# A change to a kernel

A Trainium2 kernel in Tile. Each change is traced through the code before it is run; then its result is given, and at the end why.

## The inputs

From the reference program:

~~~python
D_MODEL = 1024
BATCH = 1
SEQ = 256
DEPTH = 2
GRID_W = 64
CTX_LEN = 256
ATTN_HEADS = 4
ATTN_HEAD_DIM = 64
ATTN_V_DIM = 2 * ATTN_HEAD_DIM
ATTN_WIDTH = ATTN_HEADS * ATTN_V_DIM
QK_WIDTH = ATTN_HEADS * 2 * ATTN_HEAD_DIM
POOL_WINDOWS = (2, 4, 8, 16)
POOL_WIDTH = D_MODEL // 4
POOL_GROUP = POOL_WIDTH // len(POOL_WINDOWS)
CONV_WIDTH = D_MODEL // 4
CONV_KERNEL = 31
CONV_PAD = CONV_KERNEL // 2
MIX_WIDTH = ATTN_WIDTH + POOL_WIDTH + CONV_WIDTH
IN_WIDTH = 2 * QK_WIDTH + ATTN_WIDTH + POOL_WIDTH + 2 * CONV_WIDTH
SPLITS = (QK_WIDTH, 2 * QK_WIDTH, 2 * QK_WIDTH + ATTN_WIDTH,
          2 * QK_WIDTH + ATTN_WIDTH + POOL_WIDTH,
          2 * QK_WIDTH + ATTN_WIDTH + POOL_WIDTH + CONV_WIDTH)
FFN_HIDDEN = ((8 * D_MODEL + 3 * 256 - 1) // (3 * 256)) * 256
ROPE_THETA = 10000.0
EPS = 1e-6
BLOCK_Q = 128
HEAD_DIM = 64
MLA_HEADS = D_MODEL // 2 // HEAD_DIM
MLA_NOPE = 64
MLA_ROPE = 32
MLA_QK = MLA_NOPE + MLA_ROPE
MLA_V = HEAD_DIM
Q_BLOCK = 128
def setup_inputs(seed=0):
    out = dict(first_inputs(seed))
    for name, value in second_inputs(seed + 1).items():
        if name != "x":
            out[name + "_2"] = value
    return out
def setup_inputs(seed=0):
    import zlib
    import numpy as np
    out = dict(_drawn_inputs(seed))
    spreads = {}
    factors = {'norm1_g': 6.968,
     'q_norm_g': 8.0,
     'k_norm_g': 8.0,
     'lambda_q1': 4.4,
     'lambda_k1': 7.047,
     'subln_g': 7.154,
     'pool_scale': 8.0,
     'conv_dw_b': 8.0,
     'conv_ln_g': 8.0,
     'conv_ln_b': 8.0,
     'norm2_g': 5.604,
     'attn_norm_2': 6.51,
     'g_cq_2': 8.0,
     'g_ckv_2': 8.0,
     'g_mla_q_2': 8.0,
     'g_mla_k_2': 8.0,
     'g_dil_q_2': 8.0,
     'g_dil_k_2': 8.0,
     'ffn_norm_2': 2.938,
     'conv_b_2': 6.028,
     'lambda_q2': 8.0}
    for name, (base, spread) in spreads.items():
        noise = np.random.default_rng([zlib.crc32(name.encode()), seed]).standard_normal(out[name].shape)
        drawn = base * np.exp(spread * noise) if base else spread * noise
        out[name] = __import__('jax').numpy.asarray(drawn.astype(out[name].dtype))
    for name, factor in factors.items():
        out[name] = (out[name] * factor).astype(out[name].dtype)
    return out
~~~

## The kernel

This version passes the check below. Parts that the changes do not touch are left out, as marked.

~~~python
import math
from contextlib import ExitStack, nullcontext
import numpy as np
import concourse.bass as bass
import concourse.tile as tile
from concourse import mybir
F32 = mybir.dt.float32
F32R = mybir.dt.float32r
BF16 = mybir.dt.bfloat16
I32 = mybir.dt.int32
AF = mybir.ActivationFunctionType
ALU = mybir.AluOpType
AX = mybir.AxisListType
PSUM = mybir.MemoryType.PSUM if hasattr(mybir, "MemoryType") else bass.MemoryType.PSUM
DRAM = bass.MemoryType.DRAM
P = 128
D = 1024
KD = D // P
SEQ = 256
DEPTH = 2
GRID_W = 64
H1, HD = 4, 64
FF = 2816
NF = FF // P
EPS = 1e-6
CONV_K = 31
CPAD = CONV_K // 2
MH, MQK, MNOPE, MROPE = 8, 96, 64, 32
QL, KVL = 384, 256
DH = 8
THETA = 10000.0
MAGIC = float(0x5F3759DF)
RND = float(1.5 * 2 ** 23)
NEG = -1.0e30
LAG = 2
TAPS = 1.4
C_ID, C_COS, C_SIN, C_INVF, C_SELC, C_SELB, NCONST = 0, 128, 256, 384, 400, 402, 402 + 256
def _bucket(rel):
    nb, n = 16, np.abs(rel)
    max_exact = nb // 2
    large = max_exact + (
        np.log(np.maximum(n, 1).astype(np.float32) / np.float32(max_exact)) / np.float32(math.log(1024 / max_exact))
        * np.float32(nb - max_exact)
    ).astype(np.int32)
    large = np.minimum(large, nb - 1)
    return (rel > 0).astype(np.int32) * nb + np.where(n < max_exact, n, large)
# ... lines 47 to 81 left out
class _Kernel:
    def __init__(self, ctx, tc, io, out):
# ... lines 84 to 87 left out
        pool = lambda name, bufs, **kw: ctx.enter_context(tc.tile_pool(name=name, bufs=bufs, **kw))
# ... lines 89 to 104 left out
    def nm(self, s):
        self.n += 1
        return f"{s}{self.n}"
    def A8(self, shape, dt=F32):
        return self.big.tile(shape, dt, tag="A8", name=self.nm("a8_"))
    def S4(self, shape, dt=F32):
        return self.s4.tile(shape, dt, tag="S4", name=self.nm("s4_"))
    def S2(self, shape, dt=F32):
        return self.s2.tile(shape, dt, tag="S2", name=self.nm("s2_"))
    def sm(self, n, dt=F32):
        assert n <= 32
        t = self.small.tile([P, 32], dt, tag="sm", name=self.nm("sm_"))
        return t[:, :n]
    def bank(self, pool="aux"):
        return getattr(self, pool).tile([P, 512], F32, tag=pool, name=self.nm(f"{pool}_"))
    def dma(self, dst, src):
        last = self.last
        with self.tc.issue_after(last) if last is not None else nullcontext():
            i = self.nc.sync.dma_start(dst, src)
        self.last = getattr(i, "ins", i)
    def mm(self, o, lhsT, rhs, start=True, stop=True):
        self.nc.tensor.matmul(o, lhsT, rhs, start=start, stop=stop)
    def rstd(self, ss, n, inv_d):
        g = self.nc.gpsimd
        v, y = self.sm(n), self.sm(n)
        g.tensor_scalar(v, ss, float(inv_d), EPS, op0=ALU.mult, op1=ALU.add)
        g.tensor_tensor(y, v, self.mhalf[:, :n], op=ALU.pow)
        return y
    def rstd8(self, ss, n, inv_d, extra=1.0):
        v_ = self.nc.vector
        v, y, a = self.sm(n), self.sm(n), self.sm(n)
        v_.tensor_scalar(v, ss, float(inv_d), EPS, op0=ALU.mult, op1=ALU.add)
        v_.tensor_scalar(y.bitcast(I32), v.bitcast(I32), -0.5, MAGIC, op0=ALU.mult, op1=ALU.add)
        for it in range(3):
            v_.scalar_tensor_tensor(a, y, -0.5, y, op0=ALU.mult, op1=ALU.mult)
            v_.tensor_mul(a, a, v)
            v_.scalar_tensor_tensor(y, a, 1.5, y, op0=ALU.add, op1=ALU.mult)
        if extra != 1.0:
            v_.tensor_scalar(y, y, float(extra), None, op0=ALU.mult)
        return y
    def pop(self, n=1):
        for _ in range(min(n, len(self.later))):
            self.later.pop(0)()
    def flush(self):
        self.pop(len(self.later))
    def load(self, view, a, b):
        n = a * b
        raw = self.wraw.tile([P, 1024], F32, tag="raw", name=self.nm("raw_"))
        self.dma(raw[:, :n].rearrange("p (a b) -> p a b", a=a), view)
        return raw
    def piece(self, view, a, b):
        nc = self.nc
        n = a * b
        raw = self.load(view, a, b)
        hl = self.whl.tile([P, 2, 1024], F32R, tag="hl", name=self.nm("hl_"))
        nc.scalar.copy(hl[:, 0, :n], raw[:, :n])
        nc.vector.tensor_sub(hl[:, 1, :n], raw[:, :n], hl[:, 0, :n].bitcast(F32))
        hi = hl[:, 0, :n].rearrange("p (a b) -> p a b", a=a)
        lo = hl[:, 1, :n].rearrange("p (a b) -> p a b", a=a)
        return hi, lo
    def wview(self, w, k0, nk, c0, c1):
        return w[k0 * P:(k0 + nk) * P, c0:c1].rearrange("(k p) c -> p k c", p=P)
    def dense(self, stat, nk, w, c0, c1, toks, evac, splits=None, kpp=None, early=False):
        n = c1 - c0
        splits = splits or [(0, n)]
        kpp = kpp or max(1, 1024 // n)
        banks = {(t, j): self.bank("acc") for t in toks for j in range(len(splits))}
        for k0 in range(0, nk, kpp):
            kn = min(kpp, nk - k0)
            hi, lo = self.piece(self.wview(w, k0, kn, c0, c1), kn, n)
            for t in toks:
                for kk in range(kn):
                    k = k0 + kk
                    for j, (s0, s1) in enumerate(splits):
                        o = banks[t, j][:, :s1 - s0]
                        self.mm(o, stat(0, k, t), hi[:, kk, s0:s1], start=(k == 0), stop=False)
                        self.mm(o, stat(0, k, t), lo[:, kk, s0:s1], start=False, stop=False)
                        self.mm(o, stat(1, k, t), hi[:, kk, s0:s1], start=False, stop=(k == nk - 1))
                if early and k0 == 0:
                    self.flush()
                if k0 + kn == nk:
                    for j, (s0, s1) in enumerate(splits):
                        evac(t, j, banks[t, j][:, :s1 - s0])
            if k0 + kn < nk:
                self.pop(-(-len(self.later) * kpp // (nk - k0 - kn)))
            yield
    def transpose4(self, srcs, rows=P):
        b = self.bank()
        for j, s in enumerate(srcs):
            self.nc.tensor.transpose(b[:rows, j * P:(j + 1) * P], s, self.ident)
        return b[:rows, :len(srcs) * P].rearrange("p (j t) -> p j t", t=P)
    def setup(self):
        nc, io = self.nc, self.io
        km = self.cst.tile([P, NCONST], F32, tag="km", name="km")
# ... lines 199 to 208 left out
        self.mean_w = self.cst.tile([P, P], F32, tag="mean_w", name="mean_w")
        nc.gpsimd.memset(self.mean_w, 1.0 / 256.0)
        self.mean_c = self.mean_w[:, 0:1]
        self.ones = self.cst.tile([P, P], F32, tag="ones", name="ones")
        nc.gpsimd.memset(self.ones, 1.0)
        self.mhalf = self.cst.tile([P, 32], F32, tag="mhalf", name="mhalf")
# ... lines 215 to 222 left out
        self.cs = self.cst.tile([P, KD, 4], F32R, tag="cs", name="cs")
        self.csf = self.cst.tile([P, KD, 2], F32, tag="csf", name="csf")
# ... lines 225 to 228 left out
    def columns(self, items, tag):
        nc = self.nc
        n = max(r + ap.shape[0] for r, ap, _ in items)
        rows = self.setp.tile([n, P], F32, tag=f"rows{tag[:3]}", name=self.nm("rows"))
# ... lines 233 to 236 left out
        def turn():
            b = self.bank()
            nc.tensor.transpose(b[:, :n], rows, self.ident[:n, :n])
            cols = self.lay.tile([P, n], F32, tag=tag, name=self.nm(tag))
            nc.vector.tensor_copy(cols, b[:, :n])
            return cols
        return turn
    def ada_bias(self, l, part, dst):
        self.dma(dst, self.io["b_mod"][l:l + 1, part * D:(part + 1) * D].partition_broadcast(P))
# ... lines 246 to 275 left out
    def ada_sums(self, l, part, streams):
        accs = {s: self.S4([P, D]) for s in streams}
        for k in range(KD):
            raw = self.load(self.wview(self.io["w_mod"][l], k, 1, part * D, (part + 1) * D), 1, D)
            for s in streams:
                c = self.csf[:, k, s:s + 1]
                if k == 0:
                    self.nc.vector.tensor_scalar(accs[s], raw, c, None, op0=ALU.mult)
                else:
                    self.nc.vector.scalar_tensor_tensor(accs[s], raw, c, accs[s], op0=ALU.mult, op1=ALU.add)
            yield
        self._accs = accs
    def rows_to_cols(self, dst, bcol):
        rows, sel = self._rows
        for n in range(2):
            b = self.bank()
            for j in range(4):
                self.mm(b[:, 2 * j:2 * j + 2], rows[n][:, j * P:(j + 1) * P], sel)
            self.nc.vector.tensor_tensor(
                dst[:, 4 * n:4 * n + 4, :], b[:, 0:8].rearrange("p (k s) -> p k s", s=2),
                bcol[:, 4 * n:4 * n + 4].unsqueeze(2).to_broadcast([P, 4, 2]), op=ALU.add)
    def sums_to_cols(self, dst, bcol):
        for s, acc in self._accs.items():
            b = self.bank()
            for j in range(KD):
                self.mm(b[:, j:j + 1], acc[:, j * P:(j + 1) * P], self.ones[:, 0:1])
            self.nc.vector.tensor_add(dst[:, :, s], b[:, 0:KD], bcol)
    def rows_to_gates(self, gates):
        rows, _ = self._rows
        for n in range(2):
            for s, g in enumerate(gates):
                b = self.bank()
                self.mm(b, self.selb[s], rows[n])
                self.nc.vector.tensor_add(g[:, n * 512:(n + 1) * 512], g[:, n * 512:(n + 1) * 512], b)
    def sums_to_gates(self, gates):
        for s, acc in self._accs.items():
            for n in range(2):
                b = self.bank()
                self.mm(b, self.ones, acc[:, n * 512:(n + 1) * 512])
                self.nc.vector.tensor_add(
                    gates[s][:, n * 512:(n + 1) * 512], gates[s][:, n * 512:(n + 1) * 512], b)
    def gate(self, l, part, slot):
        g = self.gatep.tile([P, D], F32, tag=f"gate{slot}", name=self.nm("gate"), bufs=1)
        self.ada_bias(l, part, g)
        return g
    def mean_square(self, x, keep=False):
        ss, v, y = self.sm(2), self.sm(1), self.sm(1)
        if keep:
            y = self.lay.tile([P, 1], F32, tag=self.nm("rs"), name=self.nm("rs"))
        g = self.nc.gpsimd
        for h in range(2):
            junk = self.junkp.tile([P, 512], BF16, tag="junk", name=self.nm("jk"))
            self.nc.scalar.activation(
                junk, x[:, h * 512:(h + 1) * 512], AF.Square, scale=D ** -0.5, accum_out=ss[:, h:h + 1])
        g.tensor_scalar(v, ss[:, 0:1], ss[:, 1:2], EPS, op0=ALU.add, op1=ALU.add)
        g.tensor_tensor(y, v, self.mhalf[:, :1], op=ALU.pow)
        return y
    def parts(self, T):
        if T > 256:
            return [self.A8([P, 4, T], F32R) for _ in range(2)]
        t = self.A8([P, 2, 4, T], F32R)
        return [t[:, 0], t[:, 1]]
    def norm_out(self, T):
        if T <= 256:
            ts = [self.A8([P, 2, 4, T], F32R) for _ in range(2)]
            return [[t[:, 0], t[:, 1]] for t in ts]
        return [[self.A8([P, 4, T], F32R) for _ in range(2)] for _ in range(2)]
    def norm_front(self, x):
        xs, r = self.S4([P, D]), self.mean_square(x)
        for h in range(2):
            cs = slice(h * 512, (h + 1) * 512)
            self.nc.vector.tensor_scalar(xs[:, cs], x[:, cs], r, None, op0=ALU.mult)
        return xs
# ... lines 349 to 371 left out
    def norm_T(self, res, toks, G, S, out, scaled=True):
        for t in toks:
            self.norm_back(self.norm_front(res(t)) if scaled else res(t), t, G, S, out)
    def norm_step(self, res, G, S, out):
        def done(t):
            xs = self.norm_front(res(t))
            self.later.append(lambda: self.norm_back(xs, t, G, S, out))
        return done
    def ffn_pair(self, hT, T, w, fp, act, split=False):
# ... lines 381 to 388 left out
        def products(dst, h, hi, lo, c0, c1):
            for j in range(2):
                o = dst[j][:, c0:c1]
                for kk in range(4):
                    wh, wl = hi[:, kk, j * P:(j + 1) * P], lo[:, kk, j * P:(j + 1) * P]
                    self.mm(o, wh, hT[0][h][:, kk, c0:c1], start=(h == 0 and kk == 0), stop=False)
                    self.mm(o, wh, hT[1][h][:, kk, c0:c1], start=False, stop=False)
                    self.mm(o, wl, hT[0][h][:, kk, c0:c1], start=False, stop=(h == 1 and kk == 3))
        held = []
        for dst, off in ((g, 0), (u, FF)):
            for h in range(2):
                c0 = off + fp * 256
                hi, lo = self.piece(self.wview(w, 4 * h, 4, c0, c0 + 256), 4, 256)
                if split:
                    products(dst, h, hi, lo, 0, 256)
                    held.append((dst, h, hi, lo))
                    self.flush()
                else:
                    products(dst, h, hi, lo, 0, T)
# ... lines 408 to 413 left out
    def glu(self, T):
        nc = self.nc
        def act(f, g, u, hi, lo):
            th = self.S2([P, T])
            nc.scalar.activation(th, g, AF.Tanh, scale=0.5)
            nc.vector.scalar_tensor_tensor(th, th, 1.0, g, op0=ALU.add, op1=ALU.mult)
            nc.vector.scalar_tensor_tensor(th, th, 0.5, u, op0=ALU.mult, op1=ALU.mult)
            nc.scalar.copy(hi, th)
            nc.vector.tensor_sub(lo, th, hi.bitcast(F32))
        return act
# ... lines 424 to 441 left out
    def ffn_narrow(self, hT, w1, w2, act, evac, done=None):
        acc = [[self.bank("acc") for _ in range(2)] for _ in range(2)]
        def second(fps, hids):
# ... lines 445 to 448 left out
            for t in range(2):
                for n in range(2):
# ... lines 451 to 457 left out
                    if fps[-1] == NF // 2 - 1:
                        evac(t, n, acc[t][n])
                        self.flush()
                if done is not None and fps[-1] == NF // 2 - 1:
                    done(t)
        hids, last = {}, NF // 2 - 1
        for fp in range(NF // 2):
            yield from self.ffn_pair(hT, 256, w1, fp, act)
            hids[fp] = self._hid
            if 0 < fp < last:
# ... lines 468 to 472 left out
    def ffn_wide(self, hT, w1, w2, act, evac, done):
        def second(acc, fps, hids, n, first, last):
            ps = [self.piece(self.wview(w2, 2 * fp, 2, n * 512, (n + 1) * 512), 2, 512) for fp in fps]
            for t in range(4):
# ... lines 477 to 484 left out
                if last:
                    evac(t, n, acc[t])
                    self.flush()
                    if n == 1 and fps[-1] == NF // 2 - 1:
                        done(t)
        for fps in (range(0, 6), range(6, 11)):
            hids, prev = {}, None
            acc = [self.bank("acc") for _ in range(4)]
            for fp in fps:
                yield from self.ffn_pair(hT, 512, w1, fp, act, split=(fp == 0))
                hids[fp] = self._hid
                if prev is not None:
# ... lines 497 to 508 left out
    def setup1(self, l):
# ... lines 510 to 528 left out
        lay = lambda shape, tag: self.lay.tile(
            shape, F32, tag=tag if len(shape) == 4 and shape[1] == 2 or tag == "poolw" else f"{tag}{l}", name=f"{tag}{l}")
        gb = self.setp.tile([P, 6, HD], F32, tag="gb", name=self.nm("gb"))
# ... lines 532 to 538 left out
        S = _Space()
# ... lines 540 to 565 left out
    def modulation(self, S, l, which, gname):
        lay = lambda tag: self.lay.tile([P, 2, KD], F32, tag=f"{tag}{l}{which}", name=f"{tag}{l}{which}")
        G, Sv = lay("G"), lay("S")
        for s in range(2):
            self.nc.vector.scalar_tensor_tensor(
                G[:, s, :], S.mod[:, 2 * which + 1, :, s], 1.0, S.cols[:, S.at[gname]:S.at[gname] + KD],
                op0=ALU.add, op1=ALU.mult)
            self.nc.vector.tensor_copy(Sv[:, s, :], S.mod[:, 2 * which, :, s])
        return (lambda t: G[:, t // 2, :]), (lambda t: Sv[:, t // 2, :])
    def start(self):
# ... lines 576 to 584 left out
        G = self.lay.tile([P, 2, KD], F32, tag="G00", name="G00")
        Sv = self.lay.tile([P, 2, KD], F32, tag="S00", name="S00")
# ... lines 587 to 614 left out
        def turn():
            for t in range(4):
                x = res[t // 2][:, t % 2, :]
                nc.vector.tensor_scalar(x, x, self.mean_square(x), None, op0=ALU.mult)
                for h in range(2):
                    b = self.transpose4([x[:, (4 * h + j) * P:(4 * h + j + 1) * P] for j in range(4)])
                    dst = xT[h][:, :, t * P:(t + 1) * P]
                    if h == 0:
                        nc.vector.tensor_copy(dst, b)
                    else:
                        nc.scalar.copy(dst, b)
# ... lines 626 to 645 left out
        S = self.setup1(0)
# ... lines 647 to 656 left out
    def qk_chunk(self, S, which, stat, w_in, toks, dstT, rq, gname):
# ... lines 658 to 661 left out
        def evac(t, j, b):
            nc.scalar.copy(s[:, t, :], b)
            sq = self.S2([P, 512])
            nc.scalar.activation(sq, b, AF.Square)
            nc.vector.tensor_reduce(ssq[:, t * 8:(t + 1) * 8], sq.rearrange("p (g d) -> p g d", d=HD), AX.X, ALU.add)
        def rope(t):
            sv = s[:, t, :].rearrange("p (g d) -> p g d", d=HD)
            tmp = self.S2([P, 8, HD])
            s4 = sv.rearrange("p g (i e) -> p g i e", e=2)
            t4 = tmp.rearrange("p g (i e) -> p g i e", e=2)
            B4 = S.ropeB[:, which, t, :].rearrange("p (i e) -> p i e", e=2)
            for e in range(2):
                nc.vector.tensor_mul(
                    t4[:, :, :, e], s4[:, :, :, 1 - e], B4[:, :, e].unsqueeze(1).to_broadcast([P, 8, 32]))
            nc.vector.tensor_mul(sv, sv, S.ropeA[:, which, t, :].unsqueeze(1).to_broadcast([P, 8, HD]))
            nc.vector.tensor_add(sv, sv, tmp)
        def finish(t):
            if t < 2:
                rope(t)
            if which == 1:
                sv = s[:, t, :].rearrange("p (g d) -> p g d", d=HD)
                nc.vector.tensor_mul(
                    sv, sv, self.rk[:, t * 8:(t + 1) * 8].unsqueeze(2).to_broadcast([P, 8, HD]))
        def turn(t):
            b2 = self.transpose4([s[:, t, j * P:(j + 1) * P] for j in range(4)])
            d = dstT[:, :, t * P:(t + 1) * P]
            if t < 2:
                nc.scalar.copy(d, b2)
            else:
                nc.scalar.activation(d, b2, AF.Identity, scale=S.col(gname))
        c0 = which * 512
        yield from self.dense(stat, KD, w_in, c0, c0 + 512, toks, evac)
        r = self.rstd8(ssq[:, :8 * nt], 8 * nt, 1.0 / HD, HD ** -0.5 if which == 0 else 1.0)
        if which == 0:
# ... lines 696 to 701 left out
    def out_proj(self, mstat, w, T, evac, done, first=4):
        k1, k2 = first, 4 - first
        nt = T // P
        toks = range(nt)
        def mms(o, t, k, hi, lo, start, stop):
            self.mm(o, mstat(0, k, t), hi, start=start, stop=False)
            self.mm(o, mstat(0, k, t), lo, start=False, stop=False)
            self.mm(o, mstat(1, k, t), hi, start=False, stop=stop)
        if nt == 2:
            acc = [[self.bank("acc") for _ in range(2)] for _ in toks]
            cs = [slice(0, 512), slice(512, 1024)]
            for k in range(k1, k1 + 4):
                hi, lo = self.piece(self.wview(w, k, 1, 0, D), 1, D)
                for t in toks:
                    for n in range(2):
                        mms(acc[t][n], t, k, hi[:, 0, cs[n]], lo[:, 0, cs[n]], k == k1, False)
                yield
            ps = [self.piece(self.wview(w, k, 1, 0, D), 1, D) for k in range(k2, k2 + 4)]
            for t in toks:
                for n in range(2):
                    for k in range(4):
                        mms(acc[t][n], t, k2 + k, ps[k][0][:, 0, cs[n]], ps[k][1][:, 0, cs[n]], False, k == 3)
                    evac(t, n, acc[t][n])
                self.flush()
                done(t)
            return
        for n in range(2):
            acc = [self.bank("acc") for _ in toks]
            load = lambda k: self.piece(self.wview(w, k, 2, n * 512, (n + 1) * 512), 2, 512)
            if n == 0:
                for k0 in (k1, k1 + 2):
                    hi, lo = load(k0)
                    for t in toks:
                        for j in range(2):
                            mms(acc[t], t, k0 + j, hi[:, j, :], lo[:, j, :], k0 + j == k1, False)
                    yield
            ks = (k2, k2 + 2) if n == 0 else (k1, k1 + 2, k2, k2 + 2)
            ps = [load(k0) for k0 in ks]
            for t in toks:
                for i, k0 in enumerate(ks):
                    for j in range(2):
                        mms(acc[t], t, k0 + j, ps[i][0][:, j, :], ps[i][1][:, j, :],
                            n == 1 and i == 0 and j == 0, i == len(ks) - 1 and j == 1)
                evac(t, n, acc[t])
                self.flush()
                if n == 1:
                    done(t)
    def layer1(self, l, S, xin, hT):
# ... lines 750 to 753 left out
        TQ = len(q_toks) * P
# ... lines 755 to 758 left out
        if l > 0:
            conv = self.conv_proj(hT, w_in, TQ, len(streams))
            next(conv)
            self.flush()
            for _ in conv:
                pass
# ... lines 765 to 769 left out
        rq = self.lay.tile([P, 4, 8], F32, tag=f"rq{l}", name=f"rq{l}")
        def main():
            yield from self.qk_chunk(S, 0, stat, w_in, q_toks, qT, rq, "q_norm_g")
            yield from self.qk_chunk(S, 1, stat, w_in, kv_toks, kT, rq, "k_norm_g")
            yield from self.pool_mix(S, stat, w_in, q_toks, band, mB)
            v.append(self.A8([P, 4, 512]))
            yield from self.dense(
                stat, KD, w_in, 1024, 1536, kv_toks, lambda t, j, b: nc.scalar.copy(v[0][:, t, :], b))
        v = []
        self.weave(main(), self.conv_mix(S, TQ, len(streams), mB), TAPS)
        self.flush()
        v = v[0]
        mA = self.parts(TQ)
        mstat = lambda hl, k, t: (mA if k < 4 else mB)[hl][:, k % 4, t * P:(t + 1) * P]
        res = {}
        def add(gts):
            def evac(t, n, b):
                cs = slice(n * 512, (n + 1) * 512)
                tmp = self.S2([P, 512])
                nc.vector.tensor_mul(tmp, b, gts[t // 2][:, cs])
                r = res[t // 2][:, t % 2, cs]
                nc.vector.tensor_add(r, r, tmp)
            return evac
        hT2 = None
        if not last:
            gates = [self.gate(l, 2, s) for s in streams]
            def side():
                yield from self.ada_rows_parts(l, 2)
                self.rows_to_gates(gates)
                for p, d in ((3, 2), (4, 3)):
                    yield from self.ada_rows_parts(l, p)
                    self.rows_to_cols(S.mod[:, d], S.part(p))
            rf = lambda t: res[t // 2][:, t % 2, :]
            out = self.out_proj(mstat, io["w_out"][l], TQ, add(gates), lambda t: done(t))
            def side_all():
                yield from side()
                for _ in range(2):
                    next(out)
                    yield
            self.weave(self.diff_attention(S, qT, kT, v, rq, q_toks, mA, LAG), side_all(), 26 / 17)
            for s, name in enumerate(("x", "ctx")):
                res[s] = self.reload(name)
# ... lines 812 to 817 left out
            def side2():
# ... lines 819 to 822 left out
                nxt.append(self.setup1(l + 1))
                yield from self.ada_sums(l, 5, streams)
                self.sums_to_gates(g2)
                nx = nxt[0]
                nx.rest()
                yield from self.setup2()
                self.gate_next = self.gate(l + 1, 2, 2)
                for p, d, st in ((0, 0, [0, 1]), (1, 1, [0, 1]), (3, 2, [0]), (4, 3, [0])):
                    yield from self.ada_sums(l + 1, p, st)
                    self.sums_to_cols(nx.mod[:, d], nx.part(p))
                yield from self.ada_sums(l + 1, 2, [0])
                self.sums_to_gates([self.gate_next])
            end = {}
            def done_ffn(t):
                if t == 0:
                    end["hT"] = self.norm_out(512)
                    end["step"] = self.norm_step(rf, *self.modulation(nxt[0], l + 1, 0, "n1"), end["hT"])
                end["step"](t)
            self.weave(
                self.ffn_wide(hT2, io["w_ffn_in"][l], io["w_ffn_out"][l], self.glu(512), add(g2), done_ffn),
                side2(), 0.85)
# ... lines 844 to 847 left out
        out = self.out_proj(mstat, io["w_out"][l], TQ, add([self.gate_next]), lambda t: done(t))
        self.weave(
            self.diff_attention(S, qT, kT, v, rq, q_toks, mA, LAG), (next(out) for _ in range(4)), 0.5)
        hT2 = self.norm_out(256)
        done = self.norm_step(lambda t: xin[:, t, :], G2, S2, hT2)
        for _ in out:
            pass
        self.flush()
        g2 = [self.gate(l, 5, 0)]
        def side3():
            yield from self.ada_sums(l, 5, [0])
            self.sums_to_gates(g2)
            bias.extend(self.dil_bias())
            nxt.append(self.prepare2(0))
            yield
            yield
            nxt[0].rest()
        bias, nxt, end = [], [], {}
        done = self.norm2(xin, lambda: nxt[0], end)
        self.weave(
            self.ffn_narrow(hT2, io["w_ffn_in"][l], io["w_ffn_out"][l], self.glu(256), add(g2), done), side3(), 0.5)
        return nxt[0], bias, end
    def reload(self, name):
        r = self.A8([P, 2, D])
        for tt in range(2):
            self.dma(r[:, tt, :], self.io[name][0, tt * P:(tt + 1) * P, :])
        return r
    def weave(self, main, side, rate):
        due = 0.0
        for _ in main:
            due += rate
            while due >= 1.0:
                due -= 1.0
                next(side, None)
        for _ in side:
            pass
    def pool_mix(self, S, stat, w_in, q_toks, band, mB):
# ... lines 885 to 888 left out
            def average(gp):
                pb = self.bank()
                for g in range(2):
                    for kt in range(2):
                        self.mm(pb[:, g * 256:(g + 1) * 256], u[:, kt, gp * P:(gp + 1) * P],
                                band[:, kt, 2 * gp + g, :], start=(kt == 0), stop=(kt == 1))
                nc.scalar.copy(pT[0:64, gp, :], pb[0:64, 0:256])
                nc.scalar.copy(pT[64:128, gp, :], pb[64:128, 256:512])
            def mix(gp):
                yb = self.bank()
                self.mm(yb[:, 0:256], S.pw[:, gp, :], pT[:, gp, :])
                hi, lo = (mB[q][:, gp, s * 256:(s + 1) * 256] for q in range(2))
                nc.scalar.activation(hi, yb[:, 0:256], AF.Identity, scale=S.col("ps", gp))
                nc.vector.scalar_tensor_tensor(
                    lo, yb[:, 0:256], S.col("ps", gp), hi.bitcast(F32), op0=ALU.mult, op1=ALU.subtract)
# ... lines 904 to 908 left out
        for k0 in range(0, KD, 4):
# ... lines 910 to 921 left out
            if k0 == 0:
                self.flush()
            yield
    def conv_room(self, ns):
        nc = self.nc
        self.up = up = self.conv.tile([P, 2, ns, SEQ + 2 * CPAD], F32, tag="up", name=self.nm("up"))
        nc.gpsimd.memset(up[:, :, :, 0:CPAD], 0.0)
        nc.gpsimd.memset(up[:, :, :, CPAD + SEQ:], 0.0)
    def conv_gate(self, ct, a, b, T, ns):
        th = self.S2([P, T])
        self.nc.scalar.activation(th, b[:, :T], AF.Tanh, scale=0.5)
        self.nc.vector.scalar_tensor_tensor(
            self.up[:, ct, :, CPAD:CPAD + SEQ], th.rearrange("p (s t) -> p s t", s=ns), 1.0,
            a[:, :T].rearrange("p (s t) -> p s t", s=ns), op0=ALU.add, op1=ALU.mult)
# ... lines 936 to 997 left out
    def diff_attention(self, S, qT, kT, v, rq, toks, mA, lag):
# ... lines 999 to 1022 left out
        def back(h, t, p):
            kt = keys(t)
            if h == 0:
                obank[t] = self.bank("ob")
            tb = self.transpose4([p[:, 0, j * P:(j + 1) * P] for j in range(len(kt))])
            aT = self.S2([P, len(kt), P])
            nc.scalar.copy(aT, tb)
            for j in range(len(kt)):
                self.mm(obank[t][:, h * P:(h + 1) * P], aT[:, j, :], v[:, kt[j], h * P:(h + 1) * P],
                        start=(j == 0), stop=(j == len(kt) - 1))
            if h == H1 - 1:
                norm(t)
# ... lines 1035 to 1044 left out
            def turn():
                tb = self.transpose4([on[:, i, :] for i in range(H1)])
                hi, lo = (mA[q][:, :, t * P:(t + 1) * P] for q in range(2))
                nc.scalar.activation(hi, tb, AF.Identity, scale=S.sg)
                nc.vector.scalar_tensor_tensor(lo, tb, S.sg, hi.bitcast(F32), op0=ALU.mult, op1=ALU.subtract)
            self.later.append(turn)
        run = []
        for t in toks:
            for h in range(H1):
                run.append((h, t, front(h, t)))
                if h == 3:
                    self.flush()
                if len(run) > lag:
                    back(*run.pop(0))
# ... lines 1059 to 1062 left out
    def setup2(self):
        nc, io = self.nc, self.io
        pr = self.small.tile([2, P], I32, tag="posr", name="posr", bufs=1)
        self.dma(pr, io["positions_2"].rearrange("o (t p) -> (o t) p", p=P))
        rb = self.small.tile([33, 8], F32, tag="relb", name="relb", bufs=1)
# ... lines 1068 to 1073 left out
        prf = self.small.tile([2, P], F32, tag="posf", name="posf", bufs=1)
# ... lines 1075 to 1097 left out
        self.mcos = self.lay.tile([P, 2, 16], F32, tag="mcos", name="mcos")
        self.msin = self.lay.tile([P, 2, 16], F32, tag="msin", name="msin")
# ... lines 1100 to 1107 left out
        yield
        yield
        dr = self.dram.tile([8, P, 511], F32, tag="dbias", name="dbias")
        nc.scalar.dma_start(dr, bv.unsqueeze(1).to_broadcast([8, P, 511]))
        self.dr = dr
    def dil_bias(self):
        out = []
        a = self.dr[:, :, :]
        for qt in range(2):
            t = self.A8([P, DH, SEQ])
            src = bass.AP(tensor=a.tensor, offset=a.offset + 255 - qt * P, ap=[[510, P], [P * 511, DH], [1, SEQ]])
            self.dma(t, src)
            out.append(t)
        return out
    def prepare2(self, l):
        nc, io = self.nc, self.io
        rows = lambda ap: ap.rearrange("(k p) -> k p", p=P)
        at, it, r = {}, [], 0
        for name, ap in (
            ("an", rows(io["attn_norm_2"][l])), ("fn", rows(io["ffn_norm_2"][l])), ("cq", rows(io["g_cq_2"][l])),
            ("ckv", rows(io["g_ckv_2"][l])), ("cb", rows(io["conv_b_2"][l])), ("w0", rows(io["conv_w_2"][l, 0])),
            ("mq", io["g_mla_q_2"][l:l + 1, 0:MNOPE]), ("mk", io["g_mla_k_2"][l:l + 1, 0:MNOPE]),
        ):
            at[name] = r
            it.append((r, ap, 0))
            r += ap.shape[0]
        for name in ("g_dil_q_2", "g_dil_k_2"):
            at[name] = r
            it += [(r, io[name][l:l + 1, :], 0), (r, io[name][l:l + 1, :], HD)]
            r += 1
        ta = self.columns(it, f"c2a_{l}")
        tb = self.columns([(0, rows(io["conv_w_2"][l, 1]), 0), (44, rows(io["conv_w_2"][l, 2]), 0)], f"c2b_{l}")
        gb = self.setp.tile([P, 2, MROPE], F32, tag="gb2", name=self.nm("gb"))
        for j, name in enumerate(("g_mla_q_2", "g_mla_k_2")):
            self.dma(gb[:, j, :], io[name][l:l + 1, MNOPE:MQK].partition_broadcast(P))
        S = _Space()
        def rest():
            ca, cb = ta(), tb()
            lay = lambda shape, tag: self.lay.tile(shape, F32, tag=f"{tag}{l}", name=f"{tag}{l}")
            S.cols = lambda name, n: ca[:, at[name]:at[name] + n]
            S.col = lambda name, j=0: ca[:, at[name] + j:at[name] + j + 1]
            S.wc = lambda t, f: (
                ca[:, at["w0"] + f:at["w0"] + f + 1] if t == 0 else cb[:, (t - 1) * 44 + f:(t - 1) * 44 + f + 1])
            S.kgain = lay([P, 1], "kgain")
            nc.vector.memset(S.kgain, 1.0)
            nc.vector.tensor_mul(S.kgain[0:MNOPE], S.col("mq")[0:MNOPE], S.col("mk")[0:MNOPE])
            S.dgain = lay([P, 1], "dgain")
            nc.vector.tensor_mul(S.dgain, S.col("g_dil_q_2"), S.col("g_dil_k_2"))
            S.rA, S.rB = lay([P, 2, 2, MROPE], "mropeA"), lay([P, 2, 2, MROPE], "mropeB")
            for j in range(2):
                for tt in range(2):
                    for e in range(2):
                        sl, so = slice(e * 16, (e + 1) * 16), slice((1 - e) * 16, (2 - e) * 16)
                        nc.vector.tensor_mul(S.rA[:, j, tt, sl], self.mcos[:, tt, :], gb[:, j, sl])
                        nc.vector.scalar_tensor_tensor(
                            S.rB[:, j, tt, sl], self.msin[:, tt, :], -1.0 if e == 0 else 1.0, gb[:, j, so],
                            op0=ALU.mult, op1=ALU.mult)
        S.rest = rest
        return S
    def norm2(self, xres, space, end):
        def done(t):
            if t == 0:
                end["hT"], end["rs"] = self.norm_out(SEQ), {}
            gain = space().cols("an", KD)
            x = xres[:, t, :]
            end["rs"][t] = self.mean_square(x, keep=True)
            self.later.append(lambda: self.norm_back(x, t, lambda t: gain, None, end["hT"]))
        return done
    def layer2(self, l, S, xres, bias, begin):
        nc, io = self.nc, self.io
        toks = [0, 1]
        last = l == DEPTH - 1
        hT, rs = begin["hT"], begin["rs"]
        rA, rB, col, wc, kgain, dgain = S.rA, S.rB, S.col, S.wc, S.kgain, S.dgain
        lay = lambda shape, tag: self.lay.tile(shape, F32, tag=f"{tag}{l}", name=f"{tag}{l}")
        def rope(x, which, t, heads):
            tmp = self.S2([P, heads, MROPE])
            for e in range(2):
                sl, so = slice(e * 16, (e + 1) * 16), slice((1 - e) * 16, (2 - e) * 16)
                nc.vector.tensor_mul(
                    tmp[:, :, sl], x[:, :, so], rB[:, which, t, sl].unsqueeze(1).to_broadcast([P, heads, 16]))
            nc.vector.tensor_mul(x, x, rA[:, which, t, :].unsqueeze(1).to_broadcast([P, heads, MROPE]))
            nc.vector.tensor_add(x, x, tmp)
        res = lambda t: xres[:, t, :]
        stat = lambda hl, k, t: hT[hl][k // 4][:, k % 4, t * P:(t + 1) * P]
        w_in = io["w_in_2"][l]
        mm, rstd = self.mm, self.rstd8
        lat = self.A8([P, 2, QL + KVL + MROPE])
        lat = {t: lat[:, t, :] for t in toks}
        ms, skr = {t: self.sm(2) for t in toks}, {t: self.sm(1) for t in toks}
        def square(b, t, n, out):
            jk = self.junkp.tile([P, 512], BF16, tag="junk", name=self.nm("jk"))
            nc.scalar.activation(jk[:, :n], b, AF.Square, scale=rs[t], accum_out=out)
        latT = [self.A8([P, 5, SEQ], F32R) for _ in range(2)]
        def turn_latent(t, q, j0, j1, g):
            for j in range(j0, j1):
                v = lat[t][:, j * P:(j + 1) * P]
                nc.vector.tensor_scalar(v, v, rl[t][q], None, op0=ALU.mult)
            b = self.transpose4([lat[t][:, j * P:(j + 1) * P] for j in range(j0, j1)])
            for j in range(j0, j1):
                hi, lo = (latT[x][:, j, t * P:(t + 1) * P] for x in range(2))
                gc = col(g, j - j0)
                nc.scalar.activation(hi, b[:, j - j0, :], AF.Identity, scale=gc)
                nc.vector.scalar_tensor_tensor(
                    lo, b[:, j - j0, :], gc, hi.bitcast(F32), op0=ALU.mult, op1=ALU.subtract)
        rl = {t: {} for t in toks}
        def ev_cq(t, j, b):
            nc.scalar.activation(lat[t][:, 0:QL], b, AF.Identity, scale=rs[t])
            square(b, t, QL, ms[t][:, 0:1])
            rl[t][0] = self.rstd(ms[t][:, 0:1], 1, 1.0 / QL)
            self.later.append(lambda: turn_latent(t, 0, 0, 3, "cq"))
        def ev_ckv(t, j, b):
            nc.scalar.activation(lat[t][:, QL:], b, AF.Identity, scale=rs[t])
            square(b[:, 0:KVL], t, KVL, ms[t][:, 1:2])
            square(b[:, KVL:], t, MROPE, skr[t])
            rl[t][1] = self.rstd(ms[t][:, 1:2], 1, 1.0 / KVL)
            self.later.append(lambda: turn_latent(t, 1, 3, 5, "ckv"))
            rope(lat[t][:, QL + KVL:].unsqueeze(1), 1, t, 1)
        dT = self.A8([P, 2, 4, SEQ])
        dqT, dkT = dT[:, 0], dT[:, 1]
        drq = lay([P, 2, 8], "drq")
        def dil_chunk(which, c0, dstT):
            sv = self.S4([P, 2, 512])
            def evac(t, j, b):
                s, sq, ssq = sv[:, t, :], self.S2([P, 512]), self.sm(8)
                nc.scalar.activation(s, b, AF.Identity, scale=rs[t])
                nc.scalar.activation(sq, b, AF.Square, scale=rs[t])
                nc.vector.tensor_reduce(ssq, sq.rearrange("p (g d) -> p g d", d=HD), AX.X, ALU.add)
                r8 = rstd(ssq, 8, 1.0 / HD, HD ** -0.5 if which == 0 else 1.0)
                if which == 0:
                    nc.vector.tensor_copy(drq[:, t, :], r8)
                else:
                    s3 = s.rearrange("p (g d) -> p g d", d=HD)
                    nc.vector.tensor_mul(s3, s3, r8.unsqueeze(2).to_broadcast([P, 8, HD]))
                def turn():
                    b2 = self.transpose4([s[:, j * P:(j + 1) * P] for j in range(4)])
                    d = dstT[:, :, t * P:(t + 1) * P]
                    if which == 0:
                        nc.scalar.copy(d, b2)
                    else:
                        nc.scalar.activation(d, b2, AF.Identity, scale=dgain)
                self.later.append(turn)
            yield from self.dense(stat, KD, w_in, c0, c0 + 512, toks, evac)
        base = QL + KVL + MROPE
        lstat = lambda hl, k, t: latT[hl][:, k, t * P:(t + 1) * P]
        qT, kT = self.A8([P, MH, SEQ]), self.A8([P, MH, SEQ])
        vv = self.A8([P, 2, 2, 512])
        mrq = lay([P, 2, 8], "mrq")
        qs, ssq, ks, ssk = {}, {}, {}, {}
        def ev_q(t, j, b):
            if j == 0:
                qs[t], ssq[t] = self.S4([P, MH, MQK]), self.sm(8)
            q3 = b.rearrange("p (h d) -> p h d", d=MQK)
            hs = slice(4 * j, 4 * j + 4)
            nc.scalar.copy(qs[t][:, hs, :], q3)
            sq = self.S2([P, 4, MQK])
            nc.scalar.activation(sq, q3, AF.Square)
            nc.vector.tensor_reduce(ssq[t][:, hs], sq, AX.X, ALU.add)
            if j == 0:
                return
            rope(qs[t][:, :, MNOPE:], 0, t, MH)
            nc.vector.tensor_copy(mrq[:, t, :], rstd(ssq[t], 8, 1.0 / MQK, MQK ** -0.5))
            def turn(g):
                b2 = self.transpose4([qs[t][:, 4 * g + i, :] for i in range(4)], rows=MQK)
                nc.scalar.copy(qT[0:MQK, 4 * g:4 * g + 4, t * P:(t + 1) * P], b2)
            for g in range(2):
                self.later.append(lambda g=g: turn(g))
        def ev_kv(t, j, b):
            if j == 0:
                if t == 0:
                    kk = self.A8([P, 2, MH, MQK])
                    ks[0], ks[1] = kk[:, 0], kk[:, 1]
                ssk[t] = self.sm(8)
            b3 = b.rearrange("p (h d) -> p h d", d=P)
            hs = slice(4 * j, 4 * j + 4)
            nc.scalar.copy(ks[t][:, hs, 0:MNOPE], b3[:, :, 0:MNOPE])
            nc.scalar.copy(vv[:, 0, t, 256 * j:256 * (j + 1)].rearrange("p (h d) -> p h d", d=64), b3[:, :, MNOPE:])
            sq = self.S2([P, 4, MNOPE])
            nc.scalar.activation(sq, b3[:, :, 0:MNOPE], AF.Square)
            nc.vector.tensor_reduce(ssk[t][:, hs], sq, AX.X, ALU.add)
            if j == 0:
                return
            nc.vector.tensor_scalar(ssk[t], ssk[t], skr[t], None, op0=ALU.add)
            r8 = rstd(ssk[t], 8, 1.0 / MQK)
            nc.vector.tensor_mul(
                ks[t][:, :, 0:MNOPE], ks[t][:, :, 0:MNOPE], r8.unsqueeze(2).to_broadcast([P, MH, MNOPE]))
            nc.vector.tensor_mul(
                ks[t][:, :, MNOPE:], lat[t][:, QL + KVL:].unsqueeze(1).to_broadcast([P, MH, MROPE]),
                r8.unsqueeze(2).to_broadcast([P, MH, MROPE]))
            def turn(g):
                b2 = self.transpose4([ks[t][:, 4 * g + i, :] for i in range(4)], rows=MQK)
                nc.scalar.activation(
                    kT[0:MQK, 4 * g:4 * g + 4, t * P:(t + 1) * P], b2, AF.Identity, scale=kgain[0:MQK])
            for g in range(2):
                self.later.append(lambda g=g: turn(g))
        def drain(g):
            for _ in g:
                pass
        drain(self.dense(stat, KD, w_in, 0, QL, toks, ev_cq, kpp=2, early=True))
        drain(self.dense(stat, KD, w_in, QL, base, toks, ev_ckv, kpp=2))
        drain(dil_chunk(0, base, dqT))
        drain(self.dense(lstat, 3, io["w_uq_2"][l], 0, 768, toks, ev_q, splits=[(0, 384), (384, 768)]))
        drain(self.dense(lambda hl, k, t: lstat(hl, 3 + k, t), 2, io["w_ukv_2"][l], 0, D, toks, ev_kv,
                         splits=[(0, 512), (512, 1024)]))
        drain(dil_chunk(1, base + 512, dkT))
        mix = [self.A8([P, 8, SEQ], F32R) for _ in range(2)]
        turned = []
        def attention(q_of, k_of, rqt, bias_of, vi):
            st = {}
            def front(t, hp):
                if hp == 0:
                    st[t] = [None, self.sm(8)]
                d = st[t][1]
                sb = self.bank().rearrange("p (h k) -> p h k", h=2)
                for i in range(2):
                    mm(sb[:, i, :], q_of(hp + 2 * i, t), k_of(hp + 2 * i))
                p, mx, nm = self.S2([P, 2, SEQ]), self.sm(2), self.sm(2)
                rr = rqt[:, t, hp:hp + 3:2]
                if bias_of is None:
                    nc.vector.tensor_reduce(mx, sb, AX.X, ALU.max)
                    nc.vector.scalar_tensor_tensor(nm, mx, -1.0, rr, op0=ALU.mult, op1=ALU.mult)
                else:
                    for i in range(2):
                        nc.vector.scalar_tensor_tensor(
                            p[:, i, :], sb[:, i, :], rr[:, i:i + 1], bias_of(hp + 2 * i, t),
                            op0=ALU.mult, op1=ALU.add)
                    nc.vector.tensor_reduce(mx, p, AX.X, ALU.max)
                    nc.vector.tensor_scalar(nm, mx, -1.0, None, op0=ALU.mult)
                for i in range(2):
                    h = hp + 2 * i
                    if bias_of is None:
                        nc.scalar.activation(p[:, i, :], sb[:, i, :], AF.Exp, scale=rr[:, i:i + 1],
                                             bias=nm[:, i:i + 1], accum_out=d[:, h:h + 1])
                    else:
                        nc.scalar.activation(
                            p[:, i, :], p[:, i, :], AF.Exp, bias=nm[:, i:i + 1], accum_out=d[:, h:h + 1])
                return t, hp, p
            def back(t, hp, p):
                if hp == 0:
                    st[t][0] = self.bank("ob")
                ob, d = st[t]
                tb = self.transpose4([p[:, i, j * P:(j + 1) * P] for i in range(2) for j in range(2)])
                pT = self.S2([P, 4, P])
                nc.scalar.copy(pT, tb)
                for i in range(2):
                    h = hp + 2 * i
                    for j in range(2):
                        mm(ob[:, h * 64:(h + 1) * 64], pT[:, 2 * i + j, :], vv[:, vi, j, h * 64:(h + 1) * 64],
                           start=(j == 0), stop=(j == 1))
                if hp < 5:
                    return
                rc = self.sm(8)
                nc.vector.reciprocal(rc, d)
                on = self.S2([P, 512])
                nc.vector.tensor_mul(
                    on.rearrange("p (h d) -> p h d", d=64), ob.rearrange("p (h d) -> p h d", d=64),
                    rc.unsqueeze(2).to_broadcast([P, 8, 64]))
                def turn():
                    tb = self.transpose4([on[:, j * P:(j + 1) * P] for j in range(4)])
                    hi, lo = (mix[q][:, 4 * vi:4 * vi + 4, t * P:(t + 1) * P] for q in range(2))
                    nc.scalar.copy(hi, tb)
                    nc.vector.tensor_sub(lo, tb, hi.bitcast(F32))
                    turned.append(t)
                self.later.append(turn)
            run = []
            for t in toks:
                for hp in (0, 1, 4, 5):
                    run.append(front(t, hp))
                    self.pop()
                    if len(run) > LAG:
                        back(*run.pop(0))
                    yield
            for x in run:
                back(*x)
                yield
        sl = lambda h: slice((h % 2) * 64, (h % 2) * 64 + 64)
        def main():
            yield from attention(
                lambda h, t: qT[0:MQK, h, t * P:(t + 1) * P], lambda h: kT[0:MQK, h, :], mrq, None, 0)
            yield from attention(
                lambda h, t: dqT[sl(h), h // 2, t * P:(t + 1) * P], lambda h: dkT[sl(h), h // 2, :], drq,
                lambda h, t: bias[t][:, h, :], 1)
        def ev_add(t, n, b):
            cs = slice(n * 512, (n + 1) * 512)
            nc.vector.tensor_add(res(t)[:, cs], res(t)[:, cs], b)
        out = self.out_proj(lambda hl, k, t: mix[hl][:, k, t * P:(t + 1) * P],
                            io["w_out_2"][l], SEQ, ev_add, lambda t: done(t), first=0)
        def side():
            yield from self.dense(
                stat, KD, w_in, base + 1024, base + 1536, toks,
                lambda t, j, b: nc.scalar.activation(vv[:, 1, t, :], b, AF.Identity, scale=rs[t]))
            while len(turned) < 2:
                yield
            for _ in range(4):
                next(out)
                yield
                yield
        self.weave(main(), side(), 0.8)
        hT2 = self.norm_out(SEQ)
        done = self.norm_step(res, lambda t: S.cols("fn", KD), None, hT2)
        drain(out)
        self.flush()
        nxt, end = [], {}
        def side2():
            if not last:
                yield
                yield
                nxt.append(self.prepare2(l + 1))
                yield
                yield
                nxt[0].rest()
        self.weave(
            self.ffn_narrow(hT2, io["w_up_2"][l], io["w_down_2"][l], self.conv_glu(wc, lambda f: col("cb", f)), ev_add,
                            self.store if last else self.norm2(xres, lambda: nxt[0], end)), side2(), 0.5)
        return None if last else nxt[0], end
    def run(self):
        self.setup()
        S, hT = self.start()
        S, x, hT = self.layer1(0, S, None, hT)
        self.store = lambda t: self.nc.sync.dma_start(self.out[0, t * P:(t + 1) * P, :], x[:, t, :])
        S, bias, begin = self.layer1(1, S, x, hT)
        for l in range(DEPTH):
            S, begin = self.layer2(l, S, x, bias, begin)
_INS = [
    "x", "c", "ctx", "c_ctx", "w_mod", "b_mod", "norm1_g", "w_in", "q_norm_g", "k_norm_g", "lambda_q1", "lambda_k1",
    "lambda_q2", "lambda_k2", "subln_g", "pool_w", "pool_scale", "conv_dw_w", "conv_dw_b", "conv_ln_g", "conv_ln_b",
    "w_out", "norm2_g", "w_ffn_in", "w_ffn_out", "positions_2", "rel_bias_2", "attn_norm_2", "w_in_2", "g_cq_2",
    "g_ckv_2", "w_uq_2", "w_ukv_2", "g_mla_q_2", "g_mla_k_2", "g_dil_q_2", "g_dil_k_2", "w_out_2", "ffn_norm_2",
    "w_up_2", "conv_w_2", "conv_b_2", "w_down_2",
]
def kernel(**inputs):
    import concourse.bacc as bacc
    from concourse.bass_utils import run_bass_kernel_spmd
    nc = bacc.Bacc("TRN2", target_bir_lowering=False, num_devices=1)
    arrays, io = {}, {}
    for name in _INS:
        arrays[f"in_{name}_dram"] = np.ascontiguousarray(inputs[name])
    for name, a in _constants().items():
        arrays[f"in_{name}_dram"] = a
    for full, a in arrays.items():
        io[full[3:-5]] = nc.dram_tensor(full, a.shape, mybir.dt.from_np(a.dtype), kind="ExternalInput").ap()
    out = nc.dram_tensor("out_0_dram", (1, SEQ, D), F32, kind="ExternalOutput").ap()
    with tile.TileContext(nc) as tc:
        with ExitStack() as ctx:
            _Kernel(ctx, tc, io, out).run()
    r = run_bass_kernel_spmd(nc, [arrays], core_ids=[0])
    return r.results[0]["out_0_dram"]
~~~

## The check

Each version is built for the chip and then run in the instruction-level simulator with its race detector on. The run must end, and the outputs must be finite and agree with the reference within bounds. A version can fail by a data race, a semaphore race, a deadlock, NaN or inf, wrong values, a read of memory that it has not written, or a refusal by the build. The simulator fills memory that was never written with NaN and refuses most reads of bytes that still belong to an earlier tile. Tile gives a tile its slot at its first write; tiles of one tag take their slots in the order in which the code first writes them, while other ready work may be reordered; a deadlock over slots is found when the kernel is built.

## Change 1, to the kernel above

~~~diff
--- before.py
+++ after.py
@@ -1309,7 +1309,6 @@
         drain(self.dense(lstat, 3, io["w_uq_2"][l], 0, 768, toks, ev_q, splits=[(0, 384), (384, 768)]))
         drain(self.dense(lambda hl, k, t: lstat(hl, 3 + k, t), 2, io["w_ukv_2"][l], 0, D, toks, ev_kv,
                          splits=[(0, 512), (512, 1024)]))
-        drain(dil_chunk(1, base + 512, dkT))
         mix = [self.A8([P, 8, SEQ], F32R) for _ in range(2)]
         turned = []
         def attention(q_of, k_of, rqt, bias_of, vi):
@@ -1393,6 +1392,8 @@
         out = self.out_proj(lambda hl, k, t: mix[hl][:, k, t * P:(t + 1) * P],
                             io["w_out_2"][l], SEQ, ev_add, lambda t: done(t), first=0)
         def side():
+            yield from dil_chunk(1, base + 512, dkT)
+            self.flush()
             yield from self.dense(
                 stat, KD, w_in, base + 1024, base + 1536, toks,
                 lambda t, j, b: nc.scalar.activation(vv[:, 1, t, :], b, AF.Identity, scale=rs[t]))
@@ -1402,7 +1403,7 @@
                 next(out)
                 yield
                 yield
-        self.weave(main(), side(), 0.8)
+        self.weave(main(), side(), 0.9)
         hT2 = self.norm_out(SEQ)
         done = self.norm_step(res, lambda t: S.cols("fn", KD), None, hT2)
         drain(out)
~~~

### Trace

1. The diff, in order.
 - Hunk 1 deletes `drain(dil_chunk(1, base + 512, dkT))`, which sat between the `ukv` dense and the `mix` tiles. It touches two `acc` banks, an S4 tile, `dkT`, and the pops of `self.later` inside that dense.
 - Hunk 2 puts the same generator at the head of `side()`, followed by `self.flush()`.
 - Hunk 3 changes the weave rate from 0.8 to 0.9.

2. Is `dkT` written before the second attention reads it? In `dense`, n = 512 gives kpp = 2, so `dil_chunk` yields four times. One `attention` yields 8 times in its loop and 2 more for the leftover backs, so `main()` yields 20 times. At 0.9, `due` is 0.9 after trip 1, with no call. Trip 2 makes side call 1 (1.8, leaving 0.8), and trips 3, 4 and 5 make calls 2, 3 and 4. Call 4 evacuates and appends both `dkT` turns. Call 5, on trip 6, ends the generator, runs `self.flush()` and begins the `vv[:, 1]` dense. The second attention's first `front` comes on trip 11, so `dkT` is written five trips earlier.

3. Is `vv[:, 1]` ready? Its four pieces are calls 5 to 8, on trips 6 to 9, and its evac lands on trip 9. The first `back` with vi = 1 is on trip 13. That closes.

4. Does `out` read `mix` too early? `turned` gets t = 0 through the turn appended on trip 6 and flushed by call 5. The turn for t = 1 is appended on trip 10 and popped after the front on trip 11. `while len(turned) < 2` holds `next(out)` back until then. With first=0 the four calls read k = 0 to 3, the vi = 0 half. That closes too. If float rounding moves call 9 by one trip, the guard still decides.

5. The removed drain also carried pops. What was in `self.later` when it ran? The `uq` dense ends with `ev_q` appending `turn(g)` twice per t, four entries. The `ukv` dense has nk = 2, n = 1024, kpp = 1. After k0 = 0, `self.pop(-(-len(self.later) * kpp // (nk - k0 - kn)))` is ceil(4·1/1) = 4, so all `qT` turns run there. At k0 = 1 (the last piece), `ev_kv` with j = 1 runs `self.later.append(lambda g=g: turn(g))` for g = 0, 1 and t = 0, 1: four turns. These are the only writers of `kT[0:MQK, 4 * g:4 * g + 4, t * P:(t + 1) * P]`. Since k0 + kn == nk, no pop follows.

6. Who ran those four turns before the change? The deleted dense did: after k0 = 0, ceil(4·2/6) = 2; after k0 = 2, ceil(2·2/4) = 1; after k0 = 4, ceil(1·2/2) = 1. All four went before its own evac. Its own two `dkT` turns then waited for the pops after `front`.

7. Who runs them now before `kT` is read? Between the `ukv` drain and `self.weave(main(), side(), 0.9)` stand only the `mix` tiles, function definitions and the creation of the `out` generator, with no pop or flush. `weave` advances `main` first. `front(0, 0)` issues `mm(sb[:, i, :], q_of(hp + 2 * i, t), k_of(hp + 2 * i))` with `k_of` = `kT[0:MQK, h, :]`, for h = 0 and 2, over all 256 columns. `self.pop()` comes only after `front` returns. At that matmul no line has written any byte of this `kT`: it is a fresh `self.A8` tile in each `layer2`, without a slot until its first write.

8. Could another writer or a dependency save it? No other line stores to `kT`. Dependencies follow the order in which the code issues accesses, so a turn issued later is ordered after this read, not before it. Trip 1's pop writes heads 0–3 for columns 0–127. On trip 2, `front(0, 1)` still reads columns 128–255 of heads 1 and 3, unwritten until `turn` for t = 1 pops on trip 3. Side call 1's dense pop comes only after trip 2's front, so it cannot reach back.

9. Remaining place: `self.flush()` in `side()` comes on trip 6, after those reads. Pool sizes for S4 and `acc` are in left-out lines and no sum is formed.

10. Weighing: the `dkT`, `vv` and `out` orders hold. The `kT` read before its first write is certain on every schedule and arises in the first layer-2 pass, at the first matmul of the first attention. The expected failure is a read of memory that was never written or still holds another tile; NaN reaching the scores would be a later symptom of the same fault.

Verdict before the run: it reads memory that it has not written, or goes out of bounds (chance of passing: 3 in 100).

### Result

The version read memory that it had not written, or went out of bounds.

~~~text
RuntimeError: Attempt to read data for sbuf tensor a8_1370_8662 (id: 1089) accessed memory that's potentially conflicting with
  - a8_1366_8657 (line 109, 
~~~

## Trying a fix

Step 7 found this fault. By the printed order of `self.nm` calls, four names before `kT` comes `latT[0]`; hence `a8_1370` is `kT`, unwritten at the first `front`, and `a8_1366` the earlier `latT[0]`. The message is cut after `line 109`.

~~~diff
--- before.py
+++ after.py
@@ -1310,4 +1310,5 @@
         drain(self.dense(lambda hl, k, t: lstat(hl, 3 + k, t), 2, io["w_ukv_2"][l], 0, D, toks, ev_kv,
                          splits=[(0, 512), (512, 1024)]))
+        self.flush()
         mix = [self.A8([P, 8, SEQ], F32R) for _ in range(2)]
         turned = []
~~~

The flush runs the four waiting `kT` turns before `weave` issues the first `front`, so every column is written first. `vv`, the `ks` tile, `kT` and `mix` keep their former order of first writes. What remains is that the moved dense now claims its S4 tile, `acc` banks and small tiles during attention; their pool sizes are unprinted, but a deadlock looks unlikely. Chance of passing: 90 in 100.

The patched version passed the check.

The run confirms that the kT turns were missing; the patched version was not run on a chip. It cures the fault, adds no more order than needed and keeps the whole change; the turns are merely no longer spread through a dense. "hence `a8_1370` is `kT`" is too strong: `vv` and `latT[1]` are also four names apart, though `vv` is written before its reads. The head of `main()` would also do for the flush.

## Why change 1 failed

Two rules decide it: by the code, a closure in `self.later` writes nothing until it is popped, and Tile orders conflicting accesses to a tile as the code issues them. Before the change, the pops inside the moved dense protected these lines. A chip would be harmed, since the matmul is issued before any write of `kT` and would score on stale bytes (not run).

The trace in hindsight. The forecast was right, and by the true cause. Step 5 with step 7 decided it.

One detail in step 8 is false: "unwritten until `turn` for t = 1 pops on trip 3". Two turns remain after trip 2's own pop, and side call 1, on the same trip, pops ceil(2·2/6) = 1 of them inside `dense`. So the t = 1, g = 0 turn runs on trip 2, still after `front(0, 1)`.

Step 9 leaves the pool sizes open; the patched version keeps the moved dense and the rate of 0.9 and passed, so they were no obstacle there.

To carry over. When code that also pops deferred closures is moved or removed, list what the queue holds at that point and find who runs each closure before the first read of the bytes it writes.
